# A change to a kernel

A Trainium2 kernel in Tile. Each change is traced through the code before it is run; then its result is given, and at the end why.

## The inputs

From the reference program:

~~~python
D_MODEL = 2048
BATCH = 1
SEQ = 512
DEPTH = 1
HEAD_DIM = 128
N_HEADS = D_MODEL // HEAD_DIM
N_FOX_HEADS = N_HEADS // 2
N_NSA_HEADS = N_HEADS - N_FOX_HEADS
NSA_GROUP = 4
NSA_KV_HEADS = N_NSA_HEADS // NSA_GROUP
D_MIX = (N_FOX_HEADS + N_NSA_HEADS) * HEAD_DIM
CMP_BLOCK = 32
CMP_STRIDE = 16
SLC_BLOCK = 64
SLC_TOPK = 16
WINDOW = 512
Q_BLOCK = 128
D_FF = -(-8 * D_MODEL // (3 * 256)) * 256
RMS_EPS = 1e-6
NEG_INF = -1e30
FORCE_SCORE = 1e9
FOX_W = N_FOX_HEADS * HEAD_DIM
NSA_W = N_NSA_HEADS * HEAD_DIM
KV_W = NSA_KV_HEADS * HEAD_DIM
IN_SPLITS = (FOX_W, FOX_W, FOX_W, N_FOX_HEADS, NSA_W, KV_W, KV_W, KV_W, KV_W, KV_W, KV_W, 3 * N_NSA_HEADS)
IN_WIDTH = sum(IN_SPLITS)
kernel_name = "hybrid_fox_nsa_parallel_heads"
_drawn_inputs = setup_inputs
def setup_inputs(seed: int = 0) -> dict:
    key = jax.random.key(seed)
    ks = jax.random.split(key, 20)
    f32 = jnp.float32
    nrm = lambda k, shape, s: jax.random.normal(k, shape, f32) * s
    gain = lambda k, shape: 1.0 + 0.02 * jax.random.normal(k, shape, f32)
    L = DEPTH
    return {
        "x": nrm(ks[0], (BATCH, SEQ, D_MODEL), 1.0),
        "attn_norm": gain(ks[1], (L, D_MODEL)),
        "w_in": nrm(ks[2], (L, D_MODEL, IN_WIDTH), D_MODEL ** -0.5),
        "fox_forget_bias": 3.0 + 0.5 * jax.random.normal(ks[3], (L, N_FOX_HEADS), f32),
        "fox_q_norm": gain(ks[4], (L, HEAD_DIM)),
        "fox_k_norm": gain(ks[5], (L, HEAD_DIM)),
        "nsa_q_norm": gain(ks[6], (L, HEAD_DIM)),
        "cmp_k_norm": gain(ks[7], (L, HEAD_DIM)),
        "slc_k_norm": gain(ks[8], (L, HEAD_DIM)),
        "win_k_norm": gain(ks[9], (L, HEAD_DIM)),
        "cmp_pos_k": nrm(ks[10], (L, CMP_BLOCK, HEAD_DIM), 0.02),
        "cmp_pos_v": nrm(ks[11], (L, CMP_BLOCK, HEAD_DIM), 0.02),
        "cmp_w_k": nrm(ks[12], (L, CMP_BLOCK, HEAD_DIM, HEAD_DIM), (CMP_BLOCK * HEAD_DIM) ** -0.5),
        "cmp_w_v": nrm(ks[13], (L, CMP_BLOCK, HEAD_DIM, HEAD_DIM), (CMP_BLOCK * HEAD_DIM) ** -0.5),
        "w_out": nrm(ks[14], (L, D_MIX, D_MODEL), D_MIX ** -0.5),
        "ffn_norm": gain(ks[15], (L, D_MODEL)),
        "w_gate": nrm(ks[16], (L, D_MODEL, D_FF), D_MODEL ** -0.5),
        "w_up": nrm(ks[17], (L, D_MODEL, D_FF), D_MODEL ** -0.5),
        "w_down": nrm(ks[18], (L, D_FF, D_MODEL), D_FF ** -0.5),
    }
def setup_inputs(seed=0):
    import zlib
    import numpy as np
    out = dict(_drawn_inputs(seed))
    spreads = {}
    factors = {'attn_norm': 4.775,
     'fox_q_norm': 8.0,
     'fox_k_norm': 8.0,
     'nsa_q_norm': 8.0,
     'cmp_k_norm': 8.0,
     'slc_k_norm': 8.0,
     'win_k_norm': 8.0,
     'cmp_pos_k': 31.684,
     'cmp_pos_v': 25.34,
     'ffn_norm': 3.953}
    for name, (base, spread) in spreads.items():
        noise = np.random.default_rng([zlib.crc32(name.encode()), seed]).standard_normal(out[name].shape)
        drawn = base * np.exp(spread * noise) if base else spread * noise
        out[name] = __import__('jax').numpy.asarray(drawn.astype(out[name].dtype))
    for name, factor in factors.items():
        out[name] = (out[name] * factor).astype(out[name].dtype)
    return out
~~~

## The kernel

This version passes the check below. Parts that the changes do not touch are left out, as marked.

~~~python
from contextlib import ExitStack
import concourse.bass as bass
import concourse.tile as tile
from concourse import mybir
from concourse._compat import with_exitstack
from concourse.masks import make_identity
F32 = mybir.dt.float32
FR = mybir.dt.float32r
AF = mybir.ActivationFunctionType
OP = mybir.AluOpType
AX = mybir.AxisListType
PSUM = bass.MemoryType.PSUM
PACE = mybir.DependencyInfo(mybir.DependencyClass.Sync, mybir.DependencyReason.DATA)
P = 128
D = 2048
T = 512
NK = D // P
HD = 128
NH = 8
NB = T // P
DFF = 5632
NF = DFF // P
NJ = NF // 2
NG = 4
HALF = 8
SCALE = HD ** -0.5
EPS = 1e-6
BIG = 1e30
FAR = 1e33
V_FQ, V_FK, V_NQ, V_CK, V_SK, V_WK = range(6)
V_AN = 6
V_FN = V_AN + NK
V_PK = V_FN + NK
V_PV = V_PK + 32
V_N = V_PV + 32
POFF = (0, 128, 384, 768)
TOFF = (0, 512, 1024, 896)
PROD = ((1, 2, 0, 0), (6, 1, 1, 0), (0, 0, 2, 0), (5, 5, 0, 1), (3, 4, 1, 1), (4, 3, 2, 1), (2, 6, 3, 0))
FORM = 2 * 7 * 256
OFF_BIG = (0,) * 16
OFF_FORM = 48
SHIFT = 8
SKEW = 48
UW = 4 * T + 64
KT = T + 32
FIN = 7
WSLOT = 2 * HALF * P + P
DOWN1 = ((2, 2, 0, 0), (0, 0, 0, 1), (1, 3, 1, 0), (3, 1, 1, 1))
DOWN2 = ((2, 2, 1, 0), (0, 1, 0, 0), (1, 0, 0, 1))
UNITS = 2 * NJ
NOX = 8
WARM = 8
@with_exitstack
def hybrid_layer(ctx: ExitStack, tc: tile.TileContext, xT, vec, ffb, wfirst, wgate, win, cmpw, wout, wgu, wdn, out):
    nc = tc.nc
    pinned = [False]
    def pin(ins):
        return tc.keep_in_program_order(ins) if pinned[0] else ins
    def tt(*args, op):
        return pin(nc.vector.tensor_tensor(*args, op=op))
    def act(*args, **kw):
        return pin(nc.scalar.activation(*args, **kw))
    def load(dst, src):
        return pin(nc.sync.dma_start(dst, src))
    pers = ctx.enter_context(tc.tile_pool(name="pers", bufs=1))
    att = ctx.enter_context(ExitStack())
    ctx.enter_context(tc.tile_pool(name="pad", bufs=1, side="right")).tile([P, 112], F32, name="pad")
    wst_ = ctx.enter_context(ExitStack())
    wpl = wst_.enter_context(tc.tile_pool(name="wpl", bufs=1, side="right"))
    oxp = att.enter_context(tc.tile_pool(name="oxp", bufs=1))
    ap_ = att.enter_context(tc.tile_pool(name="att", bufs=1))
    ps = ctx.enter_context(tc.tile_pool(name="ps", bufs=1, space=PSUM))
    nc.scalar.preload_act_table_set("natural_log_exp_and_others")
    vt = pers.tile([P, V_N], F32, name="vt")
    bigm = pers.tile([P, 16 * 2 * T + 128], FR, name="bigm")
    def big(i):
        at = i * 2 * T + OFF_BIG[i]
        return bigm[:, at:at + 2 * T].rearrange("p (s t) -> p s t", s=2)
    dr = ctx.enter_context(tc.tile_pool(name="dr", bufs=1, space=bass.MemoryType.DRAM))
    wsum = [dr.tile([P, 2, T], F32, name=f"wsum{u}") for u in range(UNITS)]
    def weight_sums():
        for u0 in range(0, UNITS, 2):
            for u in (u0, u0 + 1):
                for i in range(2):
                    yield wsum[u][:, i], wdn[u, :, i * T:(i + 1) * T], {}
            for u in (u0, u0 + 1):
                for i in range(2):
                    yield wsum[u][:, i], wdn[u, :, 3 * T:], {"accum_op": OP.add}
    wsums = weight_sums()
    def sum_weights(after):
        step = next(wsums, None)
        if step is not None:
            d = nc.gpsimd.dma_start(step[0], step[1], **step[2])
            tc.add_manual_dep(d.ins, after.ins.name, PACE)
    def ftile(name):
        return pers.tile([P, T], F32, tag="f", name=name, bufs=4)
    def split(dst, src, scale=None, neg=None):
        if scale is None:
            act(dst[:, 0], src, AF.Copy)
            tt(dst[:, 1], src, dst[:, 0].bitcast(F32), op=OP.subtract)
        else:
            nc.scalar.activation(dst[:, 0], src, AF.Copy, scale=scale)
            nc.vector.scalar_tensor_tensor(dst[:, 1], src, scale, dst[:, 0].bitcast(F32),
                                           op0=OP.mult, op1=OP.subtract)
    def load_w(src, name, skew=0):
        n = src.shape[-1]
        st = wpl.tile([P, HALF * P], F32, tag="ws", name=f"ws_{name}", bufs=3)
        load(st[:, :n], src)
        wp = wpl.tile([P, WSLOT], FR, tag="wp", name=f"wp_{name}", bufs=2)
        wp = wp[:, skew:skew + 2 * HALF * P].rearrange("p (s c) -> p s c", s=2)
        split(wp[:, :, :n], st[:, :n])
        return wp
    def mm3(o, lh, ll, rh, rl, start, stop):
        nc.tensor.matmul(o, lh, rh, start=start, stop=False)
        nc.tensor.matmul(o, lh, rl, start=False, stop=False)
        nc.tensor.matmul(o, ll, rh, start=False, stop=stop)
    def run(steps):
        for _ in steps:
            pass
    def weave(main, sides, at=0):
        done = [0] * len(sides)
        for i, _ in enumerate(main, at + 1):
            for s, (lo, hi, n, gen) in enumerate(sides):
                while done[s] < n and i >= lo + (hi - lo) * done[s] / n:
                    next(gen, None)
                    done[s] += 1
    def gemm_steps(o, srcs, mov, name):
        k = 0
        for j, src in enumerate(srcs):
            wp = load_w(src, f"{name}_{j}")
            for kk in range(src.shape[-1] // P):
                s = slice(kk * P, (kk + 1) * P)
                mm3(o, wp[:, 0, s], wp[:, 1, s], mov[k][:, 0, :], mov[k][:, 1, :],
                    k == 0, k == len(mov) - 1)
                k += 1
                yield
        assert k == len(mov)
    def gemm(*args):
        run(gemm_steps(*args))
    nc.scalar.dma_start(vt, vec)
    def v1(i):
        return vt[:, i:i + 1]
    ident = pers.tile([P, P], F32, name="ident")
    make_identity(nc, ident)
    onesf = ftile("onesf")[:, :P]
    nc.vector.memset(onesf, 1.0)
    ones = pers.tile([P, P], FR, name="ones")
    nc.vector.tensor_copy(ones, onesf)
    def rsqrt(dst, src, n, tmp):
        nc.scalar.activation(dst, src, AF.Ln, scale=1.0 / n, bias=EPS)
        nc.scalar.activation(dst, dst, AF.Exp, scale=-0.5)
        nc.scalar.activation(tmp, dst, AF.Square)
        nc.vector.scalar_tensor_tensor(tmp, src, n * EPS, tmp, op0=OP.add, op1=OP.mult)
        nc.vector.tensor_scalar(tmp, tmp, -0.5 / n, 1.5, op0=OP.mult, op1=OP.add)
        nc.vector.tensor_tensor(dst, dst, tmp, op=OP.mult)
    def colsum(o, src, fr):
        split(fr, src)
        nc.tensor.matmul(o, ones, fr[:, 0], start=True, stop=False)
        nc.tensor.matmul(o, ones, fr[:, 1], start=False, stop=True)
    xg = []
    acc = pers.tile([P, T], F32, name="acc")
    rstd = pers.tile([P, T], F32, name="rstd")
    def row_rstd(name):
        fr = ap_.tile([P, 2, T], FR, tag="fr", name=f"fr_{name}")
        o = ps.tile([P, T], F32, tag="m", name=f"ps_{name}")
        colsum(o, acc, fr)
        rsqrt(rstd, o, float(D), ftile(f"tmp_{name}"))
    dc = ap_.tile([P, NB, 32], F32, name="dc")
    nc.gpsimd.iota(dc, pattern=[[P, NB], [-16, 32]], base=-31, channel_multiplier=1, allow_small_or_imprecise_dtypes=True)
    mc = ap_.tile([P, NB, 32], F32, name="mc")
    nc.vector.tensor_scalar(mc, dc, 0.0, None, op0=OP.is_ge)
    nc.gpsimd.affine_select(dc, dc, pattern=[[P, NB], [-16, 32]], compare_op=OP.is_ge, fill=FAR, base=-31, channel_multiplier=1)
    gneg = ap_.tile([P, 2], F32, name="gneg")
    nc.vector.tensor_scalar_mul(gneg[:, 0:1], v1(V_FQ), -SCALE)
    nc.vector.tensor_scalar_mul(gneg[:, 1:2], v1(V_NQ), -SCALE)
    nproj = [0]
    live = {}
    rT = ap_.tile([P, NB], F32, name="rT")
    e2 = ap_.tile([P, NB], F32, name="e2")
    def token_rstd():
        o = ps.tile([P, T], F32, tag="m", name="ps_rT")
        for i in range(NB):
            nc.tensor.transpose(o[:, i * P:(i + 1) * P], rstd[:, i * P:(i + 1) * P], ident)
        nc.vector.tensor_copy(rT, o[:, ::P])
        nc.vector.tensor_tensor(e2, rT, rT, op=OP.mult)
        nc.vector.reciprocal(e2, e2)
        nc.vector.tensor_scalar_mul(e2, e2, HD * EPS)
    def scaled(z, name):
        t = oxp.tile([P, T], F32, tag="ox", name=f"t_{name}", bufs=NOX)
        nc.vector.tensor_tensor(t, z, rstd, op=OP.mult)
        return t
    def unit(z, name, src, per, width, n, done):
        groups = len(z)
        for j in range(NK // per):
            wp = load_w(src[j], f"{name}_{j}", SKEW)
            for g in range(groups):
                for kk in range(per):
                    k = j * per + kk
                    w = slice(kk * width, kk * width + n)
                    for b in range(NB // groups):
                        c = slice((g * NB // groups + b) * P, (g * NB // groups + b + 1) * P)
                        o = z[g][:, b]
                        nc.tensor.matmul(o, xg[k][:, 0, c], wp[:, 0, w], start=(k == 0 and b == 0), stop=False,
                                         skip_group_check=True)
                        nc.tensor.matmul(o, xg[k][:, 0, c], wp[:, 1, w], start=False, stop=False, skip_group_check=True)
                        nc.tensor.matmul(o, xg[k][:, 1, c], wp[:, 0, w], start=False, stop=(k == NK - 1),
                                         skip_group_check=True)
                    if groups == 2 or kk % 2:
                        yield
                if j == NK // per - 1:
                    done(g)
    def pair_steps(name, done):
        i = nproj[0]
        nproj[0] += 1
        z = [ps.tile([P, 2, 2 * P], F32, tag="g", name=f"ps_{name}{g}", bufs=2) for g in range(2)]
        yield from unit(z, name, win[i], 4, 2 * P, 2 * P, lambda g: done(g, z[g]))
    def spare(name, dtype=F32):
        return oxp.tile([P, 5 * T], dtype, tag="x5", name=name)
    def spare_unit(name):
        return spare(name, FR)
    def unit_tile(name):
        return ap_.tile([P, UW], FR, tag="u", name=name, bufs=4)
    def normed(na, nb, ga, gb, tile=unit_tile):
        t = ap_.tile([P, NB, 2, P], F32, tag="tk", name=f"t_{na}")
        st = ap_.tile([P, 3, NB, 2], F32, tag="sn", name=f"sn_{na}", bufs=2)
        w, y, v = st[:, 0], st[:, 1], st[:, 2]
        def done(g, z):
            c = slice(2 * g, 2 * g + 2)
            nc.scalar.activation(t[:, c].rearrange("p b a d -> p b (a d)"), z, AF.Copy)
            sq = ftile(f"sq_{na}{g}")
            nc.scalar.activation(sq, z.rearrange("p b c -> p (b c)"), AF.Square)
            nc.vector.tensor_reduce(w[:, c], sq.rearrange("p (b a d) -> p b a d", b=2, a=2), axis=AX.X, op=OP.add)
        yield from pair_steps(na, done)
        def finish():
            nc.vector.tensor_tensor(w, w, e2[:, :, None].to_broadcast([P, NB, 2]), op=OP.add)
            nc.scalar.activation(y, w, AF.Ln, scale=1.0 / HD)
            nc.scalar.activation(y, y, AF.Exp, scale=-0.5)
            nc.vector.scalar_tensor_tensor(v, w, -0.5 / HD, y, op0=OP.mult, op1=OP.mult)
            nc.vector.tensor_tensor(v, v, y, op=OP.mult)
            nc.vector.scalar_tensor_tensor(y, v, 1.5, y, op0=OP.add, op1=OP.mult)
            nc.vector.tensor_tensor(t, t, y[:, :, :, None].to_broadcast([P, NB, 2, P]), op=OP.mult)
            yield
            r = tile(na)
            at = [r[:, a * 2 * T:(a + 1) * 2 * T].rearrange("p (s t) -> p s t", s=2) for a in range(2)]
            if na[:2] == "ks":
                kc = r[:, :2 * KT].rearrange("p (s t) -> p s t", s=2)
                live["kc" + na[2:]], live["kt" + na[2:]] = kc, r
                at = [kc[:, :, 32:], r[:, 2 * KT:].rearrange("p (s t) -> p s t", s=2)]
                if na == "ks1":
                    nc.scalar.activation(kc[:, :, :32], Kc[:, :, 32:].bitcast(F32), AF.Copy)
            for a, (name, gain) in enumerate(((na, ga), (nb, gb))):
                o = ps.tile([P, T], F32, tag="t", name=f"nT_{name}", bufs=2)
                for i in range(NB):
                    nc.tensor.transpose(o[:, i * P:(i + 1) * P], t[:, i, a, :], ident)
                d = at[a]
                split(d, o, gain)
                live[name] = d
                yield
        live["finish"] = finish()
    def stream(units):
        behind = iter(())
        for steps in units:
            for i, _ in enumerate(steps):
                if i in (FIN, FIN + 2):
                    next(behind, None)
                yield
            behind = live.pop("finish", iter(()))
            next(behind, None)
        live["finish"] = behind
    def split_values(r, i, z):
        nc.scalar.activation(r[:, 0, i], z, AF.Copy, scale=rT[:, i:i + 1])
        nc.vector.scalar_tensor_tensor(r[:, 1, i], z, rT[:, i:i + 1], r[:, 0, i].bitcast(F32), op0=OP.mult, op1=OP.subtract)
    def value_tile(na, nb):
        r = unit_tile(na)[:, :4 * T].rearrange("p (s b c) -> p s b c", s=2, b=NB)
        live[na], live[nb] = r[:, :, :, :P], r[:, :, :, P:]
        return r
    def values(na, nb):
        r = []
        def done(g, z):
            if not r:
                r.append(value_tile(na, nb))
            for b in range(2):
                split_values(r[0], 2 * g + b, z[:, b])
        yield from pair_steps(na, done)
    def values_and_gates(na, nb):
        z = [ps.tile([P, 1, 2 * P + 32], F32, tag=tag, name=f"ps_fg{i}", bufs=2) for i, tag in enumerate(("g", "g", "s", "s"))]
        r = []
        def done(i):
            if not r:
                r.append(value_tile(na, nb))
            split_values(r[0], i, z[i][:, 0, :2 * P])
            nc.vector.tensor_scalar_mul(tf[:, i], z[i][:, 0, 2 * P:], rT[:, i:i + 1])
        yield from unit(z, "fg", wgate, 2, 3 * P, 2 * P + 32, done)
    def both_keys(kt, x):
        first = x * KT
        second = 2 * KT + x * T - 32
        a = kt[:, first:first + P + 32]
        return bass.AP(tensor=a.tensor, offset=a.offset, ap=[a.ap[0], [second - first, 2], [1, P + 32]])
    class Branch:
        def __init__(self, name, q, k, v, nbs, gcol):
            self.name, self.q, self.k, self.v, self.nbs, self.gcol = name, q, k, v, nbs, gcol
        def scores(self):
            name, q, k = self.name, self.q, self.k
            self.p = p = ap_.tile([P, 1280], F32, tag="p", name=f"p_{name}", bufs=2)
            st = ap_.tile([P, 3, NB], F32, tag="st", name=f"st_{name}", bufs=4)
            for i in reversed(range(NB)):
# ... lines 307 to 309 left out
                if i == 0 and self.kc is not None:
                    if self.start:
                        live["m"] = ps.tile([P, T], F32, tag="m", name=f"m_{name}")
# ... lines 313 to 317 left out
                elif self.kc is not None and self.start and i < NB - 1:
                    s = ps.tile([P, T], F32, tag="s", name=f"s_{name}{i}", bufs=2)
# ... lines 320 to 322 left out
                elif i == 0:
                    s = ps.tile([P, T], F32, tag="s", name=f"s_{name}{i}", bufs=2)
# ... lines 325 to 330 left out
                else:
                    s = ps.tile([P, T], F32, tag="s", name=f"s_{name}{i}", bufs=2)
# ... lines 333 to 346 left out
        def transposes(self):
            name, p = self.name, self.p
            self.pt = pt = ap_.tile([P, 2, 1280], FR, tag="pt", name=f"pt_{name}")
            for js in ((0,), (1, 3), (2,)):
                b = ps.tile([P, T], F32, tag="t", name=f"pT_{name}{js[0]}", bufs=2)
# ... lines 352 to 360 left out
        def pv(self, o, start, stop):
            v, pt = live[self.v], self.pt
            for n, j in enumerate((0, 1, 3, 2)):
                c = slice(TOFF[j], TOFF[j] + T - j * P)
                mm3(o[:, j * P:], v[:, 0, j], v[:, 1, j], pt[:, 0, c], pt[:, 1, c],
                    start and n == 0, stop and n == NB - 1)
                yield
    oT = {}
    def keep(h, o):
# ... lines 370 to 372 left out
        if h < NH - 3:
            if h == 0:
                live["x5"] = spare("o_fox")
            oT[h] = live["x5"][:, h * T:(h + 1) * T]
        elif h < NH - 1:
            oT[h] = ap_.tile([P, 2 * T], F32, tag=("fr", "tk")[h - NH + 3], name=f"o{h}")[:, :T]
        else:
            oT[h] = oxp.tile([P, T], F32, tag="ox", name=f"o{h}", bufs=NOX)
        nc.scalar.activation(oT[h], o, AF.Copy)
    def windows(which, pos):
        for half in range(2):
            if half == 0:
                xb = (ap_.tile([P, 2 * 1280], FR, tag="pt", name=f"xb_{which}") if which == "kc" else spare_unit(f"xb_{which}"))
# ... lines 386 to 390 left out
            for g in range(2):
                tmp = ftile(f"xt_{which}{half}{g}").rearrange("p (l n) -> p l n", l=16)
                pv = vt[:, pos + 16 * half:pos + 16 * half + 16, None].to_broadcast([P, 16, 32])
                nc.vector.tensor_tensor(tmp, tokens[which][g].rearrange("p (n l) -> p l n", l=16), pv, op=OP.add)
                nc.scalar.activation(at[:, 0, g], tmp, AF.Copy)
                nc.vector.tensor_tensor(at[:, 1, g], tmp, at[:, 0, g].bitcast(F32), op=OP.subtract)
                yield
    def window(which, l):
        at = l % 16 * P + l // 16
        return live[which, l // 16][:, at:at + P]
    def compress(which):
        z = ps.tile([P, 2, P], F32, tag="m", name=f"z_{which}")
        wi = 0 if which == "kc" else 4
        for b in range(8):
            st = oxp.tile([P, T], F32, tag="ox", name=f"ws_{which}{b}", bufs=NOX)
            nc.sync.dma_start(st, cmpw[wi + b // 2, :, b % 2 * T:(b % 2 + 1) * T])
            wp = ap_.tile([P, 2, T], FR, tag="p", name=f"wp_{which}{b}", bufs=2)
            split(wp, st)
# ... lines 409 to 412 left out
        keep_z = ap_.tile([P, NB, 32], F32, tag="ct", name=f"zs_{which}", bufs=2)
# ... lines 414 to 417 left out
        if which == "kc":
            zks = ftile("zks")[:64, :P]
            ss = ap_.tile([64, 4], F32, name="ss")
# ... lines 421 to 424 left out
            zkT = ps.tile([P, 64], F32, tag="t", name="zkT", bufs=2)
            nc.tensor.transpose(zkT, zks, ident[:64, :64])
            split(Kc, zkT, v1(V_CK))
            nc.scalar.activation(live["kc0"][:, :, :32], Kc[:, :, :32].bitcast(F32), AF.Copy)
        else:
            yield
            hl = ap_.tile([P, 2, P], FR, tag="p", name="Vhl", bufs=2)[:64]
            nc.scalar.activation(hl[:, 0], r, AF.Copy)
            nc.vector.tensor_tensor(hl[:, 1], r, hl[:, 0].bitcast(F32), op=OP.subtract)
            yield
            for g in range(2):
# ... lines 436 to 439 left out
    def compressed(h, q, t):
# ... lines 441 to 448 left out
        st = ap_.tile([P, 3, NB], F32, tag="st", name=f"stc{h}", bufs=4)
        nc.vector.tensor_tensor(t[:, NB - 1], t[:, NB - 1], s[:, 32:64], op=OP.add)
        nc.vector.scalar_tensor_tensor(t, dc, slope, t, op0=OP.mult, op1=OP.add)
        nc.vector.tensor_reduce(st[:, 0], t, axis=AX.X, op=OP.min)
        nc.vector.tensor_tensor(t, t, st[:, 0, :, None].to_broadcast([P, NB, 32]), op=OP.subtract)
        nc.scalar.activation(t, t, AF.Exp, scale=-1.0)
        nc.vector.tensor_tensor(t, t, mc, op=OP.mult)
# ... lines 456 to 460 left out
        pc = ap_.tile([P, NB, 3, 32], F32, tag="pc", name=f"pc{h}")
        nc.scalar.activation(pc, t[:, :, None, :].to_broadcast([P, NB, 3, 32]), AF.Copy)
        yield
        b = ps.tile([P, T], F32, tag="t", name=f"pcT{h}", bufs=2)
        for i in range(NB):
            nc.tensor.transpose(b[:96, i * P:(i + 1) * P], pc[:, i].rearrange("p r c -> p (r c)"), ident)
        pt = ap_.tile([P, T], FR, tag="fr", name=f"ptc{h}")
        nc.scalar.activation(pt[:96], b[:96], AF.Copy)
        nc.vector.tensor_tensor(pt[32:64], b[32:64], pt[32:64].bitcast(F32), op=OP.subtract)
        yield
        nc.tensor.matmul(live["o"], Vc[:, g], pt[:96], start=False, stop=False)
        yield
    gate = ap_.tile([P, NB, 24], F32, name="gate")
    tf = ap_.tile([P, NB, 32], F32, name="tf")
    ncq = ap_.tile([P, NB, NH], F32, name="ncq")
    Kc = ap_.tile([P, 2, 64], FR, name="Kc")
    Vc = ap_.tile([96, 2, P], FR, name="Vc")
    cumd = dr.tile([NH, T], F32, name="cumd")
    tokens = {}
    def gates():
        bf = ap_.tile([P, NH], F32, name="bf")
        nc.sync.dma_start(bf, bass.AP(tensor=ffb.tensor, offset=ffb.offset, ap=[[0, P], [1, NH]]))
        nc.scalar.activation(gate, tf[:, :, 8:32], AF.Exp, scale=-1.0)
        nc.vector.tensor_scalar_add(gate, gate, 1.0)
        nc.vector.reciprocal(gate, gate)
        lf = ap_.tile([P, 3, NB, NH], F32, name="lf")
# ... lines 487 to 489 left out
        nc.scalar.activation(lf[:, 1], lf[:, 1], AF.Ln, bias=1.0)
        nc.vector.scalar_tensor_tensor(lf[:, 2], lf[:, 0], 0.0, lf[:, 1], op0=OP.min, op1=OP.subtract)
        lfr = ap_.tile([P, 2, NB, NH], FR, name="lfr")
        split(lfr, lf[:, 2])
        tri = ap_.tile([P, T], FR, tag="fr", name="tri")
        trif = ftile("trif")
        nc.vector.memset(trif, 1.0)
        nc.gpsimd.affine_select(trif, trif, pattern=[[1, T]], compare_op=OP.is_ge, fill=0.0, base=0, channel_multiplier=-1)
        nc.vector.tensor_copy(tri, trif)
        yield
        cu = ps.tile([P, T], F32, tag="m", name="ps_cum")
# ... lines 501 to 506 left out
        nc.vector.tensor_copy(cum[:NH], cu[:NH])
        nc.sync.dma_start(cumd, cum[:NH])
        yield
        tq = ps.tile([P, NB, NH], F32, tag="t", name="ps_cq", bufs=2)
# ... lines 511 to 513 left out
    def slopes(h):
        nb = ap_.tile([P, T], F32, tag="nb", name=f"nb{h}", bufs=2)
        nc.gpsimd.iota(nb, pattern=[[-1, T]], base=384, channel_multiplier=1, allow_small_or_imprecise_dtypes=True)
        nc.gpsimd.tensor_scalar(nb, nb, 2.0 ** -(h + 1), 0.0, op0=OP.mult, op1=OP.add)
        nc.gpsimd.affine_select(nb, nb, pattern=[[-1, T]], compare_op=OP.is_ge, fill=FAR, base=384, channel_multiplier=1)
        live[f"nb{h}"] = nb
    def forget_row(h):
        if h < NH:
            live[f"ck{h}"] = ck = ap_.tile([P, T], F32, tag="ck", name=f"ckb{h}")
            nc.sync.dma_start(ck, cumd[h:h + 1, :].to_broadcast([P, T]))
    def branches(first, last):
        for h in range(first, last):
            if h < NH:
# ... lines 527 to 531 left out
                for b, c in (("s", 1), ("w", 2)):
                    br = Branch(f"{b}{h}", q, live[f"k{b}{g}"], f"v{b}{g}", lambda i: nb[:, T - P * (i + 1):], 3 * h + c)
                    br.head, br.start, br.stop, br.kc, br.kt = NH + h, b == "s", b == "w", live[f"kc{g}"], live[f"kt{g}"]
                    if b == "s":
                        br.ct = ap_.tile([P, NB, 32], F32, tag="ct", name=f"ct{h}", bufs=2)
# ... lines 537 to 540 left out
            else:
# ... lines 542 to 546 left out
                def nbs(i):
                    n = P * (i + 1)
                    nb = ap_.tile([P, T], F32, tag="nb", name=f"nbf{f}{i}", bufs=2)
                    nc.gpsimd.tensor_scalar(nb[:, :n], ck[:, :n], ncq[:, i, f:f + 1], 1.0, op0=OP.add, op1=OP.mult)
                    nc.gpsimd.affine_select(nb[:, n - P:n], nb[:, n - P:n], pattern=[[-1, P]], compare_op=OP.is_ge,
                                            fill=BIG, base=0, channel_multiplier=1)
                    return nb[:, :n]
                br = Branch(f"f{f}", q, k, f"vf{f}", nbs, None)
                br.head, br.start, br.stop, br.side, br.kc = f, True, True, iter(()), None
                br.more = lambda: forget_row(f + 1)
                yield br
    def attend(brs):
        def products(b):
            if b.start:
                live["o"] = ps.tile([P, T], F32, tag="o", name=f"o_{b.name}")
            c = b.pv(live["o"], b.start, b.stop)
            for _ in range(3):
                next(c)
            yield
            run(c)
            if b.start and not b.stop:
                next(b.side)
                return
            keep(b.head, live["o"])
            yield
        last = None
        for b in brs:
            a = b.scores()
            t = last.transposes() if last else iter(())
            for n in range(4):
                next(a)
                next(t, None)
                if n == 0:
                    b.more()
                if n == 3 and not b.start:
                    next(b.side)
                if n != 2 or not b.start:
                    yield
                if n == 3 and b.start and b.head >= NH:
                    next(b.side)
                    yield
            if last:
                yield from products(last)
            last = b
        t = last.transposes()
        next(t)
        next(t)
        yield
        run(t)
        yield
        yield from products(last)
    def chain(*gens):
        for g in gens:
            yield from g
    def nsa_q(h):
        return normed(f"qn{h}", f"qn{h + 1}", gneg[:, 1:2], gneg[:, 1:2], spare_unit if h % 4 == 0 else unit_tile)
    def fox_qk(h):
        return normed(f"qf{h}", f"kf{h}", gneg[:, 0:1], v1(V_FK))
    def fox_v(h):
        return values(f"vf{h}", f"vf{h + 1}")
    def nsa_k(g):
        return normed(f"ks{g}", f"kw{g}", v1(V_SK), v1(V_WK))
    first = [ps.tile([P, T], F32, tag=tag, name=f"ps_first{i}", bufs=2) for i, tag in enumerate("sstt")]
    early = spare("early")
    warm = ps.tile([P, NB, P], F32, tag="g", name="warm", bufs=2)
    for i in range(WARM):
        tc.keep_in_program_order(nc.tensor.matmul(warm, ones, ones[:, None, :].to_broadcast([P, NB, P]), start=True, stop=True))
    def square(k, xs):
        if k == 0:
            tc.keep_in_program_order(nc.scalar.activation(acc, xs, AF.Square))
        else:
            sq = ftile(f"sq{k}")
            nc.scalar.activation(sq, xs, AF.Square)
            nc.vector.tensor_tensor(acc, acc, sq, op=OP.add)
    for k in range(NK):
        xs = oxp.tile([P, T], F32, tag="ox", name=f"x_{k}", bufs=NOX)
        nc.sync.dma_start(xs, xT[k])
        ws = early[:, k % 5 * T:(k % 5 + 1) * T]
        nc.sync.dma_start(ws, wfirst[k])
        t = big(k)
        wp = wpl.tile([P, WSLOT], FR, tag="wp", name=f"w0p_{k}", bufs=2)
        wp = wp[:, :2 * HALF * P].rearrange("p (s c) -> p s c", s=2)
        cs = [slice(j * P, (j + 1) * P) for j in range(4)]
        if k == 0:
            g = v1(V_AN)
            order0 = tc.keep_in_program_order
            order0(nc.scalar.activation(t[:, 0], xs, AF.Copy, scale=g))
            order0(nc.vector.tensor_copy(wp[:, 0, :T], ws))
            order0(nc.vector.tensor_tensor(wp[:, 1, :T], ws, wp[:, 0, :T].bitcast(F32), op=OP.subtract))
            order0(nc.vector.scalar_tensor_tensor(t[:, 1], xs, g, t[:, 0].bitcast(F32), op0=OP.mult, op1=OP.subtract))
            for wl, xl in ((0, 0), (1, 0), (0, 1)):
                for j in range(4):
                    order0(nc.tensor.matmul(first[j], wp[:, wl, cs[j]], t[:, xl], start=not wl + xl, stop=False))
        else:
            split(t, xs, v1(V_AN + k))
            split(wp[:, :, :T], ws)
            for j in range(4):
                mm3(first[j], wp[:, 0, cs[j]], wp[:, 1, cs[j]], t[:, 0], t[:, 1], False, k == NK - 1)
            if k == 1:
                square(0, xg_in)
            square(k, xs)
        xg_in = xs
        xg.append(t)
    k0 = nsa_k(0)
    next(k0)
    row_rstd("r1")
    def unload():
        token_rstd()
        yield
        for j, which in enumerate(("kc", "vc")):
            tokens[which] = []
            for g in range(2):
                tokens[which].append(scaled(first[2 * j + g], f"{which}{g}"))
                yield
    order = list(range(NH, 2 * NH)) + list(range(NH))
    om = []
    def out_split():
        t = big(len(om))
        split(t, oT[order[len(om)]])
        om.append(t)
    def out_splits():
        for _ in range(8):
            out_split()
            yield
    U = 32
    units = [k0, values_and_gates("vs0", "vw0"), nsa_q(0), nsa_q(2), nsa_k(1), nsa_q(4), values("vs1", "vw1"), nsa_q(6),
             fox_qk(0), fox_v(0)]
    for h in range(0, NH - 2, 2):
        units += [fox_qk(h + 1), fox_qk(h + 2), fox_v(h + 2)]
    units.append(fox_qk(NH - 1))
    rest = attend(branches(0, 2 * NH))
    plan = [(2, 30, 9, chain(unload(), windows("kc", V_PK))), (26, 42, 4, windows("vc", V_PV)),
            (34, 62, 36, compress("kc")), (66, 105, 52, chain(gates(), compress("vc")))]
    first_score = 3 * U + FIN + 4
    plan.append((first_score, 10 * U, 8 * 9 + 7 * 2, rest))
    for a, b in ((10.05, 11.25), (11.35, 12.55), (12.6, 14.25), (14.35, 15.55), (15.6, 17.25), (17.35, 18.55), (18.6, 20)):
        plan.append((a * U, b * U, 5, rest))
    plan.append((19 * U + 17, 20 * U, 8, out_splits()))
    weave(stream(units), plan)
    x1steps = {}
    z = [ps.tile([P, T], F32, tag="g", name=f"po{n}", bufs=2) for n in (0, HALF)]
    def first_outs():
        wp = {}
        for m, k0, k1 in ((0, 0, 8), (1, 0, 8), (0, 8, 14), (1, 8, 12), (0, 14, 16), (1, 12, 16)):
            if k0 % HALF == 0:
                n = m * HALF
                wp[m] = load_w(wout[n, k0 // HALF], f"o{n}_{k0 // HALF}")
            for k in range(k0, k1):
                if k == len(om):
                    out_split()
                c = slice(k % HALF * P, (k % HALF + 1) * P)
                mm3(z[m], wp[m][:, 0, c], wp[m][:, 1, c], om[k][:, 0, :], om[k][:, 1, :], k == 0, k == NK - 1)
                yield
    plan = [(7, 10, 2, live.pop("finish")), (9, 27, 12, rest)]
    weave(first_outs(), plan)
    run(rest)
    att.close()
    ffp = ctx.enter_context(tc.tile_pool(name="ffp", bufs=1, reuse_waits="tile"))
    x1d = [dr.tile([P, T], F32, name=f"x1d{n}") for n in range(NK)]
    ad = [dr.tile([P, 7, 256], F32, name=f"ad{j}") for j in range(NJ)]
    forma = ffp.tile([P, 2 * FORM + OFF_FORM], FR, tag="fa", name="forma", bufs=1)
    formx = ffp.tile([P, 2 * FORM], FR, name="formx")
    formy = ffp.tile([P, 2 * FORM], FR, tag="fy", name="formy", bufs=1)
    def cut(m, at, n):
        return m[:, at:at + n]
# ... lines 712 to 715 left out
    def form_sums(raw):
        tt(raw[:, 3:5], raw[:, 7:8].to_broadcast([P, 2, 256]), raw[:, 0:3:2], op=OP.subtract)
        tt(raw[:, 5], raw[:, 4], raw[:, 0], op=OP.subtract)
        tt(raw[:, 6], raw[:, 5], raw[:, 1], op=OP.add)
    def form_parts(pair, raw):
        split(forms[pair].rearrange("p s f t -> p s (f t)"), raw[:, 0:7].rearrange("p f t -> p (f t)"))
    def x1_steps(m):
        pair, second = m // 2, m % 2
        n = pair + HALF * second
        xr = ftile(f"xr{n}")
        load(xr, xT[n])
        t = ftile(f"x1_{n}")
        yield
        tt(t, live["z"], xr, op=OP.add)
        pin(nc.scalar.dma_start(x1d[n], t))
        if not second:
            live["raw"] = ffp.tile([P, 8, 256], F32, tag="r", name=f"raw{pair}", bufs=2)
        raw = live["raw"]
        act(raw[:, 1:3] if second else raw[:, 0:8:7], t.rearrange("p (h t) -> p h t", h=2), AF.Copy, scale=v1(V_FN + n))
        sq = xr
        act(sq, t, AF.Square)
# ... lines 737 to 748 left out
    for m in range(2, NK):
        n = m // 2 + HALF * (m % 2)
        z = ps.tile([P, T], F32, tag="g", name=f"po{n}", bufs=2)
# ... lines 752 to 770 left out
    fpl = ctx.enter_context(tc.tile_pool(name="fpl", bufs=1, side="right", reuse_waits="tile"))
    cb = fpl.tile([P, 4, T], F32, name="cb")
    fpl.tile([P, WSLOT - 4 * T], F32, name="between")
    ca = fpl.tile([P, 4, T], F32, name="ca")
    cc = fpl.tile([P, 2, T], F32, name="cc")
    cslots = [ca[:, 0:2], ca[:, 2:4], cc]
    asum = cb.rearrange("p a t -> p (a t)").rearrange("p (f t) -> p f t", f=8)
    def ctile():
        cslots.append(cslots.pop(0))
        return cslots[-1]
    raws = {}
    ORDER = list(range(2 * NJ * NG))
    ORDER[-2:] = ORDER[:-3:-1]
    def fetch(i):
        if i >= 2 * NJ * NG:
            return
        if i in (1, 4):
            r = (asum if i == 1 else ca.rearrange("p a t -> p (a t)").rearrange("p (f t) -> p f t", f=8))
        else:
            pool, tag, bufs = (fpl, "r0", 1) if i == 0 or i % 3 == 2 else (ffp, "r", 2)
            r = pool.tile([P, 8, 256], F32, tag=tag, name=f"r{i}", bufs=bufs)
        raws[i] = r
        load(r[:, 0:4].rearrange("p f c -> p (f c)"), wgu[i // NG % 2, i // NG // 2, ORDER[i] % NG])
    def sums(i):
        r = raws[i]
        tt(r[:, 4:6], r[:, 1:3], r[:, 0:1].to_broadcast([P, 2, 256]), op=OP.add)
        tt(r[:, 6], r[:, 4], r[:, 2], op=OP.add)
        tt(r[:, 7], r[:, 6], r[:, 3], op=OP.add)
    def part_steps(i):
        r = raws.pop(i)
        n = FORM // 2
        dst = [cut(bigm, FORM * (1 + i % 2) + 128 + at, n) for at in (0, n + (SHIFT if i == 1 or i % 16 == 7 else 0))]
        src = r[:, 1:8].rearrange("p f c -> p (f c)")
        split_w[i] = [x.rearrange("p (f c) -> p f c", f=7) for x in dst]
        h = act(dst[0], src, AF.Copy)
        for _ in range(2 if i % 40 == 20 else 1):
            sum_weights(h)
        yield
        tt(dst[1], src, dst[0].bitcast(F32), op=OP.subtract)
    def parts(i):
        run(part_steps(i))
    def halves(x):
        return x.rearrange("p (h t) -> p h t", h=2)
    def both(x):
        return x[:, None].to_broadcast([P, 2, 256])
    def evict(q, name):
# ... lines 817 to 822 left out
        tt(halves(c[:, 0]), halves(q[0]), both(s1), op=OP.add)
        tt(v, q[2][:, 256:512], u, op=OP.subtract)
        yield
        tt(halves(c[:, 1]), halves(q[1]), both(v), op=OP.add)
        tt(u, u, q[1][:, 256:512], op=OP.subtract)
        yield
        tt(u, q[3][:, 0:256], u, op=OP.add)
    fr2 = big(15)
    def row_rstd2(os):
        tmp = ftile("tmp_r2")
        for h, o in enumerate(os):
            c = slice(h * 256, (h + 1) * 256)
            for hl in range(2):
                nc.tensor.matmul(o, ones, fr2[:, hl, c], start=False, stop=(hl == 1), skip_group_check=True)
            rsqrt(rstd[:, c], o, float(D), tmp[:, c])
    def gate_out(j, q):
        yield from evict(q, f"g{j}")
        g = live[f"g{j}"]
        tt(g, g, rstd[:, None, :].to_broadcast([P, 2, T]), op=OP.mult)
        yield
        act(g, g, AF.Silu)
        yield
    def up_out(j, q):
        yield from evict(q, f"u{j}")
        g, u = live.pop(f"g{j}"), live.pop(f"u{j}")
        tt(asum[:, 0:6:5], u[:, :, 0:256], g[:, :, 0:256], op=OP.mult)
        yield
        tt(asum[:, 1:7:5], u[:, :, 256:512], g[:, :, 256:512], op=OP.mult)
        tt(asum[:, 2:4], asum[:, 0:1].to_broadcast([P, 2, 256]), asum[:, 1:6:4], op=OP.subtract)
        tt(asum[:, 7], asum[:, 3], asum[:, 1], op=OP.subtract)
        tt(asum[:, 4], asum[:, 7], asum[:, 6], op=OP.add)
        yield
        pin(nc.scalar.dma_start(ad[j], asum[:, 1:8]))
    WAT = [(formx, 80)] + [(bigm, i * 32 * P) for i in range(3)]
    AAT = [(formx, 33 * P), (bigm, 96 * P + OFF_FORM), (bigm, 112 * P + OFF_FORM)]
    RING = [(fpl, "r0", 1), (ffp, "r", 2), (ffp, "r", 2)]
    raww, rawa, ahead = {}, {}, {}
    turn = [0, 0]
    def fetch2(dst, src):
        d = nc.sync.dma_start(dst, src)
        tc.keep_in_program_order(d)
        return d
    def t2(j):
        m, at = (live["fa"], j - 8) if 8 <= j < 16 else (live["fy"], j if j < 8 else j - 8)
        return cut(m, at * T, T)
    def pass_of(i):
        return i // (2 * NJ), i // NJ % 2, i % NJ
    def load_w(i):
# ... lines 871 to 874 left out
        else:
            pool, tag, bufs = RING[turn[0] % 3]
            turn[0] += 1
            r = pool.tile([P, 4 * T], F32, tag=tag, name=f"wd{i}", bufs=bufs)
# ... lines 879 to 886 left out
    def load_a(i):
        second, j = pass_of(i)[1:]
        at = (8 + 2 * (turn[1] % 3)) * T
        turn[1] += 1
        rawa[i] = cut(live["fa"], at, (3 if second else 4) * 256)
        d = fetch2(rawa[i], ad[j][:, 4:7] if second else ad[j][:, 0:4])
        if i == 2:
            tc.add_manual_dep(d.ins, live["w0"].ins.name, PACE)
    def split2(dst, src):
        h = act(dst[0], src, AF.Copy)
        tt(dst[1], src, dst[0].bitcast(F32), op=OP.subtract)
        return h
    def keep_t2(i):
        r = raww.pop(i)
        tt(t2(i % NJ), r[:, T:2 * T], r[:, 2 * T:3 * T], op=OP.add)
# ... lines 902 to 921 left out
    SETS = (("s", "s", "t", "o"), ("g", "g", "m", "t"))
    BUFS = {"s": 2, "t": 2, "g": 2, "o": 1, "m": 1}
    LAST = 2 * NJ * NG - 1
# ... lines 925 to 939 left out
    for j in range(NJ):
        for which in range(2):
            q = [ps.tile([P, T], F32, tag=tag, name=f"q{which}{j}_{i}", bufs=BUFS[tag])
                 for i, tag in enumerate(SETS[which])]
            for g in range(NG):
# ... lines 945 to 952 left out
                if i == LAST - 2:
                    live["fa"] = ffp.tile([P, 2 * FORM + OFF_FORM], F32, tag="fa", name="rawm", bufs=1)
# ... lines 955 to 978 left out
                    run(x1s)
                    fetch(5)
                elif i == 2:
                    fetch(6)
                if j == 0 and which == 1 and g == 1:
                    row_rstd2([sets[0][3][:, 256:512], q[3][:, 256:512]])
                next(pending, None)
                if i >= LAST - 1:
                    ahead[i - LAST + 1] = splits(i - LAST + 1)
            sets = [q]
            pending = chain(pending, (up_out if which else gate_out)(j, q))
    live["fy"] = ffp.tile([P, 2 * FORM], F32, tag="fy", name="t2m", bufs=1)
    def banks(name, tags):
        return [ps.tile([P, T], F32, tag=tag, name=f"{name}_{i}", bufs=BUFS[tag]) for i, tag in enumerate(tags)]
    kept = [cb, ca]
    def keep1(q, b):
        act(kept[0][:, q], b[0], AF.Copy)
        tt(halves(kept[1][:, q]), halves(b[1]), both(kept[0][:, q, :256]), op=OP.add)
    def fold_early(q):
        y = [k[:, q] for k in kept]
        tt(halves(y[1]), halves(y[1]), both(y[0][:, 256:]), op=OP.subtract)
        yield
        tt(y[0][:, :256], y[0][:, :256], y[1][:, :256], op=OP.subtract)
        yield
        for i in range(2):
            tt(y[i], y[i], rstd, op=OP.mult)
            pin(nc.gpsimd.dma_start(y[i], x1d[8 + 2 * q + i], accum_op=OP.add))
            yield
    def finish_late(q, b):
        s4, s62 = cc[:, q // 2, q % 2 * 256:(q % 2 + 1) * 256], ftile(f"s62_{q}")
        act(s62, b[0], AF.Copy)
        act(s4, b[1][:, :256], AF.Copy)
        yield
        y = [k[:, q] for k in kept]
        def residual(i):
            pin(nc.gpsimd.dma_start(acc, x1d[2 * q + i]))
        def put(i):
            tt(y[i], y[i], acc, op=OP.add)
            pin(nc.gpsimd.dma_start(out[2 * q + i], y[i]))
        residual(1)
        tt(s4, s4, y[0][:, 256:], op=OP.add)
        tt(halves(y[1]), halves(y[1]), both(s4), op=OP.subtract)
        yield
        tt(y[0][:, :256], y[0][:, :256], y[1][:, :256], op=OP.subtract)
        tt(y[0], y[0], s62, op=OP.add)
        yield
        tt(y[1], y[1], rstd, op=OP.mult)
        put(1)
        residual(0)
        yield
        tt(y[0], y[0], rstd, op=OP.mult)
        yield
        put(0)
        yield
    def finish(q, b):
        y = [k[:, q] for k in kept]
        n = 8 + 2 * q
        t4, t62 = ftile(f"t4_{q}"), ftile(f"t62_{q}")
        tt(halves(t4), both(b[1][:, :256]), halves(rstd), op=OP.mult)
        tt(y[1], y[1], t4, op=OP.subtract)
        fetch2(out[n + 1], y[1])
        tt(y[0][:, :256], y[0][:, :256], t4[:, :256], op=OP.add)
        yield
        tt(t62, b[0], rstd, op=OP.mult)
        if q < 3:
            tt(y[0], y[0], t62, op=OP.add)
            fetch2(out[n], y[0])
        else:
            for to, dma in ((slice(0, 256), nc.sync), (slice(256, T), nc.scalar)):
                tt(y[0][:, to], y[0][:, to], t62[:, to], op=OP.add)
                pin(dma.dma_start(out[n][:, to], y[0][:, to]))
        yield
    TAGS = ("ss", "to", "gg", "mt")
    for ps_ in range(4):
        p, second = ps_ // 2, ps_ % 2
        b = [banks(f"pd{ps_}{i}", t) for i, t in enumerate(TAGS)]
        prods = DOWN2 if second else DOWN1
        ends = []
        extra = chain(load_w(2 * NJ), load_w(2 * NJ + 1)) if ps_ == 1 else iter(())
        def got(j):
            i = ps_ * NJ + j
            if i not in ahead:
                load_a(i)
                run(load_w(i))
                ahead[i] = splits(i)
                if not second:
                    keep_t2(i)
            return j, *ahead.pop(i)
        def block(js, parts, end=None):
            ws = [got(j) for j in js]
            if end and ps_ < 3:
                run(extra)
                nxt = [(ps_ + 1) * NJ + n for n in range(2)]
                for i in nxt:
                    load_a(i)
                    run(load_w(i) if i not in raww else ())
                for i in nxt:
                    ahead[i] = splits(i)
                    if ps_ == 1:
                        keep_t2(i)
            if ps_ == 0 and js[0] == 0:
                for _ in range(3):
                    next(pending)
                for i in range(2):
                    keep_t2(i)
            next(pending, None)
            for qs in parts:
                for j, w, a in ws:
                    for q in qs:
                        for fa, fb, k, h in prods:
                            for xp in range(2):
                                nc.tensor.matmul(b[q][k][:, h * 256:(h + 1) * 256], w[0][:, fb, q * P:(q + 1) * P], a[xp][:, fa],
                                                 start=(j == 0 and h == 0 and xp == 0), stop=False, skip_group_check=True)
                for q in qs:
                    for fa, fb, k, h in prods:
                        for j, w, a in ws:
                            nc.tensor.matmul(b[q][k][:, h * 256:(h + 1) * 256], w[1][:, fb, q * P:(q + 1) * P], a[0][:, fa],
                                             start=False, stop=(j == NJ - 1), skip_group_check=True)
                    if end:
                        end(q)
        def closing(js):
            ws = [got(j) for j in js]
            next(pending, None)
            for q in range(4):
                steps = finish(q, b[q])
                for n, (fa, fb, k, h) in enumerate(prods):
                    o = b[q][k][:, h * 256:(h + 1) * 256]
                    c = slice(q * P, (q + 1) * P)
                    for j, w, a in ws:
                        for xp in range(2):
                            nc.tensor.matmul(o, w[0][:, fb, c], a[xp][:, fa], start=False, stop=False, skip_group_check=True)
                    for j, w, a in ws:
                        nc.tensor.matmul(o, w[1][:, fb, c], a[0][:, fa], start=False, stop=(j == NJ - 1), skip_group_check=True)
                    if n != 1:
                        next(steps, None)
        def last(q):
            if not second:
                keep1(q, b[q])
                if p:
                    ends.append(fold_early(q))
            else:
                ends.append(finish_late(q, b[q]))
                next(ends[-1])
# ... lines 1122 to 1134 left out
def _tiles(w, np):
    k, n = w.shape
    w = w.reshape(2, k // (2 * P), P, n // P, P)
    return np.ascontiguousarray(w.transpose(3, 0, 2, 1, 4)).reshape(n // P, 2, P, -1)
def _blocks(w, np):
    w = w.reshape(2, NG, 2, P, -1, 2, P)
    w = np.stack([w[0, ..., 1, :], w[0, ..., 0, :], w[1, ..., 1, :], w[1, ..., 0, :]])
    return np.ascontiguousarray(w.transpose(4, 1, 3, 0, 2, 5)).reshape(-1, NG, P, 4 * 2 * P)
def kernel(x, attn_norm, w_in, fox_forget_bias, fox_q_norm, fox_k_norm, nsa_q_norm, cmp_k_norm, slc_k_norm,
# ... lines 1144 to 1147 left out
    def f(a):
        return np.asarray(a)[0]
# ... lines 1150 to 1156 left out
    def cols(*names):
        return np.concatenate([wi[:, cut[m] + P * i:cut[m] + P * (i + 1)] for m, i in names], axis=1)
# ... lines 1159 to 1168 left out
    fg = fg.reshape(8, 2, P, 3 * P).transpose(0, 2, 1, 3).reshape(8, P, 6 * P)
    vec = np.concatenate(
        [np.stack([f(a) for a in (fox_q_norm, fox_k_norm, nsa_q_norm, cmp_k_norm, slc_k_norm, win_k_norm)], axis=1),
         f(attn_norm).reshape(NK, P).T, f(ffn_norm).reshape(NK, P).T, f(cmp_pos_k).T, f(cmp_pos_v).T], axis=1)
# ... lines 1173 to 1176 left out
    arrays = {
        "xT": f(x).T.reshape(NK, P, T),
        "vec": vec,
        "ffb": f(fox_forget_bias),
        "wfirst": wi[:, cut["kc"]:cut["kc"] + 4 * P].reshape(NK, P, 4 * P),
        "wgate": fg,
        "win": wpairs,
# ... lines 1184 to 1190 left out
    args = [nc.dram_tensor(n, a.shape, mybir.dt.from_np(a.dtype), kind="ExternalInput").ap()
            for n, a in arrays.items()]
    args.append(nc.dram_tensor("out", (NK, P, T), F32, kind="ExternalOutput").ap())
# ... lines 1194 to 1199 left out
~~~

## The check

Each version is built for the chip and then run in the instruction-level simulator with its race detector on. The run must end, and the outputs must be finite and agree with the reference within bounds. A version can fail by a data race, a semaphore race, a deadlock, NaN or inf, wrong values, a read of memory that it has not written, or a refusal by the build. The simulator fills memory that was never written with NaN and refuses most reads of bytes that still belong to an earlier tile. Tile gives a tile its slot at its first write; tiles of one tag take their slots in the order in which the code first writes them, while other ready work may be reordered; a deadlock over slots is found when the kernel is built.

## Change 1, to the kernel above

~~~diff
--- before.py
+++ after.py
@@ -137,7 +137,6 @@
         assert k == len(mov)
     def gemm(*args):
         run(gemm_steps(*args))
-    nc.scalar.dma_start(vt, vec)
     def v1(i):
         return vt[:, i:i + 1]
     ident = pers.tile([P, P], F32, name="ident")
@@ -622,7 +621,11 @@
         xs = oxp.tile([P, T], F32, tag="ox", name=f"x_{k}", bufs=NOX)
         nc.sync.dma_start(xs, xT[k])
         ws = early[:, k % 5 * T:(k % 5 + 1) * T]
-        nc.sync.dma_start(ws, wfirst[k])
+        if k == 0:
+            nc.scalar.dma_start(ws, wfirst[k])
+            nc.sync.dma_start(vt, vec)
+        else:
+            nc.sync.dma_start(ws, wfirst[k])
         t = big(k)
         wp = wpl.tile([P, WSLOT], FR, tag="wp", name=f"w0p_{k}", bufs=2)
         wp = wp[:, :2 * HALF * P].rearrange("p (s c) -> p s c", s=2)
@@ -1035,9 +1038,9 @@
         n = 8 + 2 * q
         t4, t62 = ftile(f"t4_{q}"), ftile(f"t62_{q}")
         tt(halves(t4), both(b[1][:, :256]), halves(rstd), op=OP.mult)
-        tt(y[1], y[1], t4, op=OP.subtract)
+        pin(nc.gpsimd.tensor_tensor(y[1], y[1], t4, op=OP.subtract))
+        tt(y[0][:, :256], y[0][:, :256], t4[:, :256], op=OP.add)
         fetch2(out[n + 1], y[1])
-        tt(y[0][:, :256], y[0][:, :256], t4[:, :256], op=OP.add)
         yield
         tt(t62, b[0], rstd, op=OP.mult)
         if q < 3:
~~~

### Trace

1. The diff, hunk by hunk.
- Hunk 1 removes `nc.scalar.dma_start(vt, vec)` from before `def v1`; it touches `vt` ([P, 102] F32, pool `pers`).
- Hunk 2, at k == 0 only, moves the load of `ws` (columns 0:512 of `early`, tag "x5") to the scalar queue and adds `nc.sync.dma_start(vt, vec)`. Trips 1 to 15 are unchanged.
- Hunk 3, in `finish`, moves `y[1] - t4` from VectorE to GpSimd and places the `y[0][:, :256] + t4[:, :256]` line before `fetch2(out[n + 1], y[1])`. It touches `cb`, `ca`, tag "f" and `out`.

2. Who writes `vt`, and where does the write now stand? The only printed write is the DMA from `vec`. It is now traced inside `for k in range(NK)` at k = 0, after the creation of `first`, `early` and `warm`. Every read of `vt` traced earlier has no writer ahead of it in program order.

3. Reads of `vt` between the old and the new position, in trace order.
- `ident`, `onesf`, `ones`, `dc`, `mc`: none uses `v1` or `vt`.
- `rsqrt`, `colsum` and `row_rstd` are definitions only.
- `nc.vector.tensor_scalar_mul(gneg[:, 0:1], v1(V_FQ), -SCALE)` stands at the top level of the kernel body and reads `vt[:, 0:1]` at once.
- `nc.vector.tensor_scalar_mul(gneg[:, 1:2], v1(V_NQ), -SCALE)` reads `vt[:, 2:3]` likewise.
- `nsa_q`, `fox_qk`, `nsa_k` and `windows` are definitions, called after the k loop.

Two VectorE instructions therefore read `vt` before the DMA is traced.

4. Can anything delay those two reads until the load lands? Tile draws dependencies from the order of accesses in the trace. Before the change the DMA came first, so both reads waited on its completion. Now the reads come first and the DMA follows them; the only edge that can arise is write-after-read, which holds the DMA behind the reads. The wait that protected `gneg` left with the removed line. The lines left out between 307 and 546 lie inside classes and functions and come after the `gneg` lines in any case. On every schedule columns 0 and 2 of `vt` are read while no instruction has written the tile, and since a tile receives its slot at its first write, the read names memory that `vt` does not yet own.

5. What follows if the run goes on past that read? Unwritten memory holds NaN in the simulator, so `gneg` would be NaN in both columns. `nsa_q(h)` passes `gneg[:, 1:2]` and `fox_qk(h)` passes `gneg[:, 0:1]` as the gain to `split(d, o, gain)`, so all 16 query heads would be NaN, then the scores, `oT` and `out`. That is a consequence; the unwritten read comes first.

6. The later reads of `vt`. At k = 0, `g = v1(V_AN)` is column 6, read by `nc.scalar.activation(t[:, 0], xs, AF.Copy, scale=g)`, traced after the new DMA. At k = 7 the column is 13 and at k = 15 it is 21. All follow the write and gain a normal dependency on it. These are sound.

7. The scalar-queue load of `ws`. The Trainium skill, page "DMA: Bandwidth & Descriptors", states that a DMA issued from ACT uses the hardware descriptor path just as one from SP does; source and destination are both F32, so no cast is needed. It is the first write of `early`. Its readers are `tensor_copy(wp[:, 0, :T], ws)` and the subtract after it. Trip k = 5 rewrites columns 0:512 from the sync queue, behind those readers through Tile's write-after-read tracking. The ordering rests on completion semaphores, not on a shared queue, so the change of queue loses nothing.

8. Hunk 3, legality. `y[1]` is `ca[:, q]` and `t4` is an `ftile`; both are SBUF F32 over partitions 0 to 127. The Trainium skill, page "PSUM — Partial Sum Buffer", bars GpSimd from PSUM; the PSUM operand `b[1]` stays on the VectorE line that produces `t4`. The GpSimd operands are allowed.

9. Hunk 3, ordering, for q = 0 (n = 8), q = 2 (n = 12), q = 3 (n = 14). GpSimd reads `t4` after VectorE writes it and updates `ca[:, q]` in place; `fetch2(out[n + 1], y[1])` is traced after it. The moved VectorE line reads `t4` and writes `cb[:, q, :256]`, disjoint from `ca`. The neighbours on the GpSimd queue are the accumulating DMAs of `fold_early` into the same `y[i]`; the lines 1122 to 1134 that drain `ends` and call `closing` are left out. The printed lines show no cycle, and the `t4` slot gains just one reader.

10. Weighing. Hunks 2 and 3 close except for the position of the `vt` load. The fault of steps 3 and 4 is certain on every schedule and falls among the first VectorE instructions. NaN would come later, and a refusal at build time is not shown by the printed lines. The version is expected to fail on the read of the unwritten `vt` by the `gneg` lines.

Verdict before the run: it reads memory that it has not written, or goes out of bounds (chance of passing: 3 in 100).

### Result

The version read memory that it had not written, or went out of bounds.

~~~text
RuntimeError: Attempt to read data for sbuf tensor vt_75 (id: 6) accessed memory that's uninitialized
~~~

## Trying a fix

Steps 3 and 4 found this: `vt_75 (id: 6)` is tile `vt`, 75 and 6 being only its labels, and the readers are the two `gneg` writes traced before the moved load. They must follow it, while the load keeps its new place.

~~~diff
--- before.py
+++ after.py
@@ -171,6 +171,4 @@
     nc.gpsimd.affine_select(dc, dc, pattern=[[P, NB], [-16, 32]], compare_op=OP.is_ge, fill=FAR, base=-31, channel_multiplier=1)
     gneg = ap_.tile([P, 2], F32, name="gneg")
-    nc.vector.tensor_scalar_mul(gneg[:, 0:1], v1(V_FQ), -SCALE)
-    nc.vector.tensor_scalar_mul(gneg[:, 1:2], v1(V_NQ), -SCALE)
     nproj = [0]
     live = {}
@@ -651,4 +649,6 @@
         xg_in = xs
         xg.append(t)
+    nc.vector.tensor_scalar_mul(gneg[:, 0:1], v1(V_FQ), -SCALE)
+    nc.vector.tensor_scalar_mul(gneg[:, 1:2], v1(V_NQ), -SCALE)
     k0 = nsa_k(0)
     next(k0)
~~~

After the k loop both `gneg` writes gain a dependency on the `vt` load, and they still precede `nsa_q(0)`, the first query unit. The tile stays declared in place, so no space is added. The remaining risk is a second fault that the first hid: the GpSimd subtraction in `finish`, its order around `fetch2`, or the moved `ws` load. The trace closes these on printed lines, so a pass is likely. Chance of passing: 86 in 100.

The patched version passed the check.

The pass confirms that both `gneg` writes now follow the `vt` load; the patched version was not run on a chip. The patch cures the fault, adds no order beyond the needed one, and gives up no part of the change. Directly after `nc.sync.dma_start(vt, vec)` in the k == 0 trip would have been another place. The `finish` and `ws` hunks passed only together with it, so neither is proven alone. The sentence before the run that the trace closes these risks on printed lines goes too far: step 9 leaves out lines 1122 to 1134, which drain `ends` and call `closing`, so for the order in `finish` it shows only that the printed lines hold no cycle.

## Why change 1 failed

Tile orders a read behind a write only when the write is traced first, so a read traced ahead of the one printed write of its tile waits for no DMA. The rule comes from Tile's dependency tracking, which goes by the order of accesses in the trace. Before the change, `nc.scalar.dma_start(vt, vec)` stood before `def v1` and protected these lines. A chip would be harmed too: `gneg` would be computed from stale SBUF bytes, and it scales the queries of all 16 heads through `split(d, o, gain)`.

The trace in hindsight. A clause of step 9 is false: it says that the `t4` slot gains a reader, but `t4` is read by two instructions both before and after the change; one of them only moves from VectorE to GpSimd. This did not affect the verdict. Steps 3 and 4 decided the case and hold. The result settles that the build did not refuse the early read, which step 10 left open. Step 9 rested partly on the left-out lines that drain `ends` and call `closing`. The failing run stopped on `vt` and does not test that step; the patched version keeps the lines of `finish` as the change left them, and it passed. The trace named no second fault, and none showed. The NaN of step 5 was never reached.

To carry over. When the write that first fills a tile, by a DMA or by an engine, is moved later in the kernel body, list every read of the bytes it writes that is traced between the old and new position, including reads through a helper such as `v1`, and count the reads inside a function where its body runs, not where it is defined.
